# A change to a kernel

A Trainium2 kernel in raw Bass for eight cores. Each change is traced through the code before it is run; then its result is given, and at the end why.

## The inputs

From the reference program:

~~~python
D_MODEL = 2048
BATCH = 4
SEQ = 2048
DEPTH = 1
N_META = 16
S5_WIDTH = 1024
S5_GROUP = 16
S5_GROUPS = S5_WIDTH // S5_GROUP
S5_STATE = 64
N_DIR = 2
CONV_WIDTH = 1024
CONV_K = 3
FFN_HIDDEN = ((math.ceil(8 * D_MODEL / 3) + 255) // 256) * 256
IN_COLS = S5_WIDTH + 3 * CONV_WIDTH + 2 * D_MODEL
RMS_EPS = 1e-6
DT_MIN = 1e-3
DT_MAX = 1e-1
LAM_RE_MAX = -1e-4
kernel_name = 'hybrid_s5_shortconv_gated_encoder_block'
def setup_inputs(seed: int = 0) -> dict:
    key = jax.random.key(seed)
    ks = jax.random.split(key, 32)
    f32 = jnp.float32
    G, P, Q = S5_GROUPS, S5_STATE, S5_GROUP
    def nrm(k, shape, scale):
        return jax.random.normal(k, shape, f32) * scale
    x = nrm(ks[0], (BATCH, SEQ, D_MODEL), 1.0)
    meta = nrm(ks[1], (N_META, D_MODEL), 1.0)
    g_mix_pre = 1.0 + nrm(ks[2], (DEPTH, D_MODEL), 0.02)
    g_mix_post = 1.0 + nrm(ks[3], (DEPTH, D_MODEL), 0.02)
    g_ffn_pre = 1.0 + nrm(ks[4], (DEPTH, D_MODEL), 0.02)
    g_ffn_post = 1.0 + nrm(ks[5], (DEPTH, D_MODEL), 0.02)
    w_in = nrm(ks[6], (DEPTH, D_MODEL, IN_COLS), D_MODEL ** -0.5)
    gate_b = nrm(ks[7], (DEPTH, 2 * D_MODEL), 0.01)
    n_idx = jnp.arange(P, dtype=f32)
    lam_re = -0.5 + nrm(ks[8], (DEPTH, N_DIR, G, P), 0.01)
    lam_im = math.pi * n_idx + nrm(ks[9], (DEPTH, N_DIR, G, P), 0.01)
    log_dt = jax.random.uniform(ks[10], (DEPTH, N_DIR, G), f32,
                                math.log(DT_MIN), math.log(DT_MAX))
    b_re = nrm(ks[11], (DEPTH, N_DIR, G, P, Q), (2.0 * Q) ** -0.5)
    b_im = nrm(ks[12], (DEPTH, N_DIR, G, P, Q), (2.0 * Q) ** -0.5)
    c_re = nrm(ks[13], (DEPTH, N_DIR, G, Q, P), (2.0 * P) ** -0.5)
    c_im = nrm(ks[14], (DEPTH, N_DIR, G, Q, P), (2.0 * P) ** -0.5)
    d_skip = nrm(ks[15], (DEPTH, S5_WIDTH), 1.0)
    w_glu = nrm(ks[16], (DEPTH, S5_WIDTH, S5_WIDTH), S5_WIDTH ** -0.5)
    b_glu = nrm(ks[17], (DEPTH, S5_WIDTH), 0.01)
    w_s_up = nrm(ks[18], (DEPTH, S5_WIDTH, D_MODEL), S5_WIDTH ** -0.5)
    conv_w = nrm(ks[19], (DEPTH, CONV_K, CONV_WIDTH), CONV_K ** -0.5)
    conv_b = nrm(ks[20], (DEPTH, CONV_WIDTH), 0.01)
    w_c_up = nrm(ks[21], (DEPTH, CONV_WIDTH, D_MODEL), CONV_WIDTH ** -0.5)
    w_o = nrm(ks[22], (DEPTH, D_MODEL, D_MODEL), D_MODEL ** -0.5)
    w_ffn_in = nrm(ks[23], (DEPTH, D_MODEL, 2 * FFN_HIDDEN), D_MODEL ** -0.5)
    w_ffn_out = nrm(ks[24], (DEPTH, FFN_HIDDEN, D_MODEL), FFN_HIDDEN ** -0.5)
    return {'x': x, 'meta': meta, 'g_mix_pre': g_mix_pre, 'g_mix_post': g_mix_post,
            'g_ffn_pre': g_ffn_pre, 'g_ffn_post': g_ffn_post, 'w_in': w_in, 'gate_b': gate_b,
            'lam_re': lam_re, 'lam_im': lam_im, 'log_dt': log_dt, 'b_re': b_re, 'b_im': b_im,
            'c_re': c_re, 'c_im': c_im, 'd_skip': d_skip, 'w_glu': w_glu, 'b_glu': b_glu,
            'w_s_up': w_s_up, 'conv_w': conv_w, 'conv_b': conv_b, 'w_c_up': w_c_up,
            'w_o': w_o, 'w_ffn_in': w_ffn_in, 'w_ffn_out': w_ffn_out}
~~~

## The kernel

This version passes the check below. Parts that the changes do not touch are left out, as marked.

~~~python
import math
from contextlib import ExitStack
import numpy as np
import ml_dtypes
import concourse.bass as bass
import concourse.mybir as mybir
from concourse.ap import AP
from concourse.bass_utils import run_bass_kernel_spmd
F32 = mybir.dt.float32
BF16 = mybir.dt.bfloat16
I32 = mybir.dt.int32
ALU = mybir.AluOpType
AF = mybir.ActivationFunctionType
D = 2048
NTOK = 1024
NROW = 2080
NCH = 260
FFN = 5632
NFC = FFN // 128
TWO_PI = 2.0 * math.pi
SIN_S = 1.0 - 1e-5
MAGIC = 1.5 * 2.0 ** 23
NCORES = 8
LO = 16512
HI = 229376
NPOS = (130, 258)
HELD = (0, 2, 4)
LATE = (6, 8, 12, 14)
EARLY = (1, 3, 5, 7, 9, 10, 11, 13, 15)
TABLE_SET = {AF.Sqrt: "sqrt", AF.Exp: "exp", AF.Gelu_apprx_tanh: "gelu", AF.Sin: "silu", AF.Tanh: "silu", AF.Silu: "silu"}
def mk(v, dims, off=0):
    return AP(v.tensor, v.offset + off, [list(v.ap[0])] + [list(d) for d in dims])
class Op:
    def __init__(self, idx, eng, fns, cost, deps, prio, dma, slot, table, lag):
        self.idx, self.eng, self.fns, self.cost, self.deps = idx, eng, fns, cost, deps
        self.prio, self.dma, self.slot, self.table, self.lag = prio, dma, slot, table, lag
        self.is_output = False
class Sched:
    ENG = ("pe", "act", "dve", "pool", "sp")
    DMA_RATE = 330e3
    PIECE = 8
    BASE = {"A": 0, "S": 100000, "M": 300000}
    BASE_D = {"pe": 200000, "act": 50000, "dve": 50000, "pool": 50000, "sp": 50000}
    def __init__(self, nc, stack):
        self.nc, self.stack = nc, stack
        self.eng = {"pe": nc.tensor, "act": nc.scalar, "dve": nc.vector, "pool": nc.gpsimd, "sp": nc.sync}
        self.ops = []
        self.last_w, self.readers, self.seen = {}, {}, set()
        self.inherit, self.touch, self.tiles = {}, {}, []
        self.stream = "A"
        self.sub = None
    def tile(self, name, shape, dtype, addr):
        nbytes = int(np.prod(shape[1:])) * (2 if dtype == BF16 else 4)
        lo, hi = addr, addr + nbytes
        assert LO + hi <= HI, ("SBUF overflow", name, hi)
        assert name not in self.touch, name
        self.inherit[name] = [n for (n, a, b) in self.tiles if a < hi and lo < b]
        self.touch[name] = set()
        self.tiles.append((name, lo, hi))
        return self.nc.alloc_sbuf_tensor_at(name, list(shape), dtype, offset=LO + addr)
    def add(self, eng, fns, cost, reads, writes, dma=None, slot=None, table=None, lag=0.0, early=0):
        idx = len(self.ops)
        deps = set()
        for k in list(reads) + list(writes):
            tn = k[0] if isinstance(k, tuple) else k
            if k not in self.seen:
                self.seen.add(k)
                for n in self.inherit.get(tn, ()):
                    deps |= self.touch[n]
            if tn in self.touch:
                self.touch[tn].add(idx)
        for k in reads:
            if k in self.last_w:
                deps.add(self.last_w[k])
            if isinstance(k, tuple) and k[0] == "ps":
                for r in self.readers.get(k, ()):
                    if self.ops[r].eng != eng:
                        deps.add(r)
        for k in writes:
            rd = self.readers.get(k, ())
            deps.update(rd)
            if k in self.last_w and not rd:
                deps.add(self.last_w[k])
        for k in reads:
            self.readers.setdefault(k, []).append(idx)
        for k in writes:
            self.last_w[k] = idx
            self.readers[k] = []
        base = self.BASE_D[eng] if self.stream == "D" else self.BASE[self.stream]
        if eng == "pe" and self.stream == "S":
            base = -50000
        prio = ((base + self.sub if self.sub is not None else base) - early, idx)
        self.ops.append(Op(idx, eng, fns, cost, deps, prio, dma, slot, table, lag))
        return self.ops[-1]
    def order(self):
        n = len(self.ops)
        users = [[] for _ in range(n)]
        left = [0] * n
        for o in self.ops:
            left[o.idx] = len(o.deps)
            for d in o.deps:
                users[d].append(o.idx)
        ready = {e: [] for e in self.ENG}
        at = [0.0] * n
        end = [0.0] * n
        for o in self.ops:
            if left[o.idx] == 0:
                ready[o.eng].append(o.idx)
        free = {e: 0.0 for e in self.ENG}
        dma_free = 0.0
        table = None
        out = []
        self.start_at = at
        while len(out) < n:
            best = None
            for e in self.ENG:
                if not ready[e]:
                    continue
                t = max(free[e], min(at[i] for i in ready[e]))
                i = min((i for i in ready[e] if at[i] <= t + 0.09), key=lambda i: self.ops[i].prio)
                t = max(t, at[i])
                if best is None or t < best[0]:
                    best = (t, i, e)
            t, i, e = best
# ... lines 125 to 130 left out
            free[e] = t + cost
            if o.dma is not None:
                s = max(t + cost, dma_free)
                dma_free = s + o.dma / self.DMA_RATE
# ... lines 135 to 137 left out
            at[i] = t
            out.append(i)
            for u in users[i]:
                left[u] -= 1
                lat = 0.25 if self.ops[u].eng != e else 0.0 if e == "pe" else 0.08
                at[u] = max(at[u], end[i] + lat + self.ops[u].lag)
                if left[u] == 0:
                    ready[self.ops[u].eng].append(u)
        self.model_end = max(end)
        return out
    def emit(self):
        seq = self.order()
        sem = {e: self.stack.enter_context(self.nc.semaphore("s_" + e)) for e in self.ENG}
# ... lines 151 to 154 left out
        def wait(e, src, val):
            if src == e and e == "pe":
                return
            if src not in cnt:
                val = dcnt[src]
            if known[e].get(src, 0) >= val:
                return
            known[e][src] = val
            self.eng[e].wait_ge(sem[src] if src in cnt else dsem[src], val)
        for i in seq:
# ... lines 165 to 172 left out
            if o.dma is not None:
                if o.slot not in dsem:
                    dsem[o.slot] = self.stack.enter_context(self.nc.semaphore("d_" + o.slot))
                    dcnt[o.slot] = 0
                dcnt[o.slot] += 16
                o.fns[0](self.eng[o.eng]).then_inc(dsem[o.slot], 16)
                where[i] = (o.slot, dcnt[o.slot])
            else:
                for f in o.fns:
                    ins = f(self.eng[o.eng])
                cnt[o.eng] += 1
                ins.then_inc(sem[o.eng], 1)
                where[i] = (o.eng, cnt[o.eng])
        for o in self.ops:
            if o.is_output:
                wait("sp", o.slot, 16)
        self.n_sems = len(dsem) + len(cnt)
    def dma(self, q, out, in_, nbytes, slot, reads=(), writes=(), is_output=False, lag=0.0):
        o = self.add(q, [lambda e: e.dma_start(out=out, in_=in_)], 1.0 if q == "pool" else 0.4, reads, writes, dma=nbytes, slot=slot, lag=lag)
        o.is_output = is_output
    def mms(self, items, reads, writes, lag=0.0):
        def one(o, l, r, st, sp):
            return lambda e: e.matmul(o, lhsT=l, rhs=r, start=st, stop=sp)
        n = self.PIECE if self.stream == "D" else len(items)
        for i in range(0, len(items), n):
            part = items[i:i + n]
            self.add("pe", [one(*it[:5]) for it in part], sum(max(0.025, it[5] / 2400.0 + 0.0025) for it in part), reads, writes, lag=lag)
    def transposes(self, items, reads, writes, early=100000):
        def one(o, i, idn):
            return lambda e: e.transpose(out=o, in_=i, identity=idn)
        self.add("pe", [one(*it) for it in items], 0.08 * len(items), reads, writes, early=early)
    def act(self, out, in_, func, n, reads, writes, bias=0.0, scale=1.0, accum=None):
        ap = (not isinstance(bias, float)) + (not isinstance(scale, float))
        cost = 0.19 + 0.09 * ap + n / 1200.0 + (0.19 if accum is not None else 0.0)
        kw = {} if accum is None else {"accum_out": accum}
        if func == AF.Copy and isinstance(scale, float) and scale == 1.0:
            fn = lambda e: e.copy(out=out, in_=in_)
        elif isinstance(bias, float) and bias == 0.0:
            fn = lambda e: e.activation(out=out, in_=in_, func=func, scale=scale, **kw)
        else:
            fn = lambda e: e.activation(out=out, in_=in_, func=func, bias=bias, scale=scale, **kw)
        self.add("act", [fn], cost, reads, writes, table=TABLE_SET.get(func))
    def tt(self, out, a, b, op, n, reads, writes, f=1.0):
        self.add("dve", [lambda e: e.tensor_tensor(out=out, in0=a, in1=b, op=op)], (n * f + 151) / 960.0, reads, writes)
    def stt(self, out, in0, scalar, in1, op0, op1, n, reads, writes):
        self.add("dve", [lambda e: e.scalar_tensor_tensor(out=out, in0=in0, scalar=scalar, in1=in1, op0=op0, op1=op1)],
                 (n + 151) / 960.0, reads, writes)
    def ts(self, out, in0, s1, s2, op0, op1, n, reads, writes, f=0.5):
        if s2 is None:
            fn = lambda e: e.tensor_scalar(out=out, in0=in0, scalar1=s1, scalar2=None, op0=op0)
        else:
            fn = lambda e: e.tensor_scalar(out=out, in0=in0, scalar1=s1, scalar2=s2, op0=op0, op1=op1)
        self.add("dve", [fn], (n * f + 151) / 960.0, reads, writes)
    def scan(self, out, d0, d1, n, reads, writes):
        self.add("dve", [lambda e: e.tensor_tensor_scan(out=out, data0=d0, data1=d1, initial=0.0, op0=ALU.mult, op1=ALU.add)],
                 (2 * n + 151) / 960.0, reads, writes)
    def copy(self, out, in_, n, reads, writes, f=1.0):
        self.add("dve", [lambda e: e.tensor_copy(out=out, in_=in_)], (n * f + 151) / 960.0, reads, writes)
    def memset(self, out, val, reads, writes):
        self.add("dve", [lambda e: e.memset(out, val)], 0.07, reads, writes)
    def fill(self, out, val, reads, writes):
        self.add("pool", [lambda e: e.memset(out, val)], 0.15, reads, writes)
    def recip(self, out, in_, reads, writes):
        self.add("dve", [lambda e: e.reciprocal(out=out, in_=in_)], 0.17, reads, writes)
    def rsum(self, out, in_, reads, writes):
        self.add("dve", [lambda e: e.tensor_reduce(out=out, in_=in_, axis=mybir.AxisListType.X, op=ALU.add)], 0.17, reads, writes)
def build_nc():
    nc = bass.Bass("TRN2", target_bir_lowering=False)
    with ExitStack() as stack:
        S = Sched(nc, stack)
        _program(nc, S)
        S.emit()
    print("model", round(S.model_end, 1), "us,", S.n_sems, "semaphores")
    return nc
def _program(nc, S):
    def din(name, shape, dt=F32):
        return nc.dram_tensor(name, list(shape), dt, kind="ExternalInput").ap()
    def scratch(name, shape, dt):
        return nc.dram_tensor(name, list(shape), dt, kind="Internal").ap()
    xseq = din("xseq", [NROW, D])
    lam_d = din("lam", [128, 192])
    pB_d = din("pB", [8, 128, 512])
# ... lines 255 to 258 left out
    gains_d = din("gains", [4, 128, D])
# ... lines 260 to 266 left out
    out_d = nc.dram_tensor("out", [NTOK, D], F32, kind="ExternalOutput").ap()
# ... lines 268 to 270 left out
    gs_d = scratch("gs_d", [16, 128, NTOK], F32)
    hs_d = scratch("hs_d", [NTOK, D], F32)
    ps = [nc.alloc_psum_tensor("ps%d" % i, [128, 512], F32) for i in range(8)]
    pools = {"s": [0, 1, 2, 3], "a": [4, 5], "t": [6, 7], "d": [4, 5, 6, 7], "all": list(range(8))}
    rr = {"s": 0, "a": 0, "t": 0, "d": 0, "all": 0}
    def bank(p):
        i = pools[p][rr[p] % len(pools[p])]
        rr[p] += 1
        return ps[i], ("ps", i)
    def flat(ap):
        n = len(ap.ap) - 1
        names = "abcdef"[:n]
        return ap.rearrange("p " + " ".join(names) + " -> p (" + " ".join(names) + ")")
    cb = S.tile("cb", [128, 464], BF16, 0)
    kpos = S.tile("kpos", [128, 260], F32, 928)
    vecs = S.tile("vecs", [128, 136], F32, 1984)
    hb = S.tile("hb", [128, 40], F32, 2528)
    small = S.tile("small", [128, 64], F32, 2688)
# ... lines 289 to 292 left out
    V_GB, V_BGLU, V_CW, V_CB, V_DSK = 0, 32, 40, 64, 72
    hT = S.tile("hT", [128, 16, 1026], BF16, 3072)
    XIN = [S.tile("xin%d" % i, [128, D], F32, a) for i, a in enumerate((35904, 44096, 52288, 197248))]
    xslot = lambda i: i if i < 4 else (i - 4) % 3
    gpre = S.tile("gpre", [128, D], F32, 60480)
    XS = [S.tile("xs%d" % i, [128, D], BF16, 68672 + 4096 * i) for i in range(2)]
    slot_of = lambda i: (0, 1, 4, 5)[i % 4] if i < 9 else i % 2 if i < 14 else i % 4
    wus = S.tile("wus", [128, 8, 16, 128], BF16, 76864)
    XSE = [S.tile("xs%d" % (4 + i), [128, D], BF16, 109632 + 4096 * i) for i in range(2)]
    XS = dict(enumerate(XS + [None, None] + XSE))
    hTf = S.tile("hTf", [128, 16, 512], BF16, 109632)
    ubuf = S.tile("ubuf", [128, 8, 8, 130], BF16, 126016)
    uedge = S.tile("uedge", [128, 8, 32], BF16, 142656)
    hTe = S.tile("hTe", [128, 16, 32], BF16, 143168)
    tiles = [("own", t) for t in range(6)] + [("edge", 0)] + [("own", t) for t in range(6, 8)] + [("far", t) for t in range(8)]
    def load_x(i):
        kind, t = tiles[i]
        xb, key = XIN[xslot(i)], ("xin%d" % xslot(i),)
        slot = "xin%d" % xslot(i)
        if kind == "edge":
            S.dma("sp", xb[0:16, :], xseq[0:16, :], 131072, slot, writes=[key + (0,)])
            S.dma("sp", xb[16:32, :], xseq[NROW - 16:NROW, :], 131072, slot, writes=[key + (1,)])
        else:
            r0 = 16 + 128 * t + (1024 if kind == "far" else 0)
            for h in range(2 if i == 3 else 1):
                c = slice(1024 * h, 1024 * h + 1024) if i == 3 else slice(0, D)
                S.dma("sp", xb[:, c], xseq[r0:r0 + 128, c], 524288 if i == 3 else 1048576, slot + "h" * h, writes=[key + (h,)] if i == 3 else [key + (0,), key + (1,)])
    g96 = S.tile("g96", [128, 128], F32, 208320)
    gpt = S.tile("gpt", [128, 128], BF16, 208832)
    expo = S.tile("expo", [128, 18 * 64], F32, 159808)
    lam = S.tile("lam_s", [128, 192], F32, 207552)
# ... lines 324 to 330 left out
    GP = [("gpt", q) for q in range(3)]
# ... lines 332 to 343 left out
    GPRE = [("gpre", w) for w in range(4)]
# ... lines 345 to 349 left out
    def norm(i):
        kind, t = tiles[i]
        P = 32 if kind == "edge" else 128
        xb, xk = XIN[xslot(i)], [("xin%d" % xslot(i), 0), ("xin%d" % xslot(i), 1)]
# ... lines 354 to 362 left out
        S.act(sc, sc, AF.Sqrt, 1, [ck], [ck], bias=1e-6, scale=1.0 / D)
# ... lines 364 to 396 left out
    def uproj(src, keys, j0, nj, far):
        off = 0 if far else 2
        for m in range(8):
            pb, pk = bank("a")
            w = 128 * nj
            S.mms([(pb[:, 0:w], wus[:, m, k, :], src[:, k, :], k == 0, k == 15, w) for k in range(16)],
                  [("wus", m)] + keys, [pk])
            S.act(ubuf[:, m, j0:j0 + nj, off:off + 128], pb[:, 0:w].rearrange("p (j n) -> p j n", j=nj), AF.Copy, w,
                  [pk], [("ubuf", m, j0 // 2 + q) for q in range(nj // 2)])
            if j0 + nj == 8:
                uout(m, far)
    def uout(m, far):
        S.dma("act", u_d[far, m], flat(ubuf[:, m, :, :]), 266240, "uo%d%d" % (far, m), reads=[("ubuf", m, q) for q in range(5)],
              writes=[("u_d", m, far)])
    def uedge_copy(far):
        src = mk(uedge[:], [[32, 8], [1, 8], [8, 2]], off=16 * far)
        dst = mk(ubuf[:], [[1040, 8], [130, 8], [1, 2]], off=128 * far)
        S.copy(dst, src, 128, ["uedge"], [("ubuf", m, 4) for m in range(8)])
# ... lines 415 to 440 left out
    S.stream = "S"
    for (dst, src, n, name) in ((lam, lam_d, 98304, "lam_s"), (vecs, vecs_d, 69632, "vecs"), (kpos, cf_d, 133120, "kpos")):
        S.dma("sp", dst[:], src, n, name, reads=[("small", 5)], writes=[name])
    tbK = S.tile("tbK", [128, 2, 18 * 64], F32, 146496)
    wtab = S.tile("wtab", [128, 2, 8 * 64], F32, 155712)
    sm = S.tile("sm", [128, 12, 64], F32, 208320)
    TT = [S.tile("tt%d" % i, [128, 18 * 64], F32, 172672 + 4608 * i) for i in range(6)]
    qi = S.tile("qi", [128, 18 * 64], I32, 172672 + 4608 * 6)
# ... lines 449 to 452 left out
    LRE, LIM, LDT = lam[:, 0:64], lam[:, 64:128], lam[:, 128:192]
    (s_lr, s_dt, s_ldt, s_th, s_zr, s_zi, s_den, s_t1, s_t2, s_t3, s_rho, s_phi) = range(12)
    def sv(i):
        return sm[:, i, :]
    def sk(i):
        return ("sm", i)
    NT = 18 * 64
    def range_reduce(r, x, q, n, keys):
        rk, xk, qk = keys
        S.ts(q, x, 1.0 / TWO_PI, None, ALU.mult, None, n, [xk], [qk])
        S.stt(r, q, -TWO_PI, x, ALU.mult, ALU.add, n, [qk, xk], [rk])
# ... lines 464 to 470 left out
    K_ = ["tt%d" % i for i in range(6)]
# ... lines 472 to 475 left out
    S.act(SS, T1, AF.Sin, NT, [K_[4]], [K_[2]], scale=SIN_S)
    S.act(T2, T1, AF.Abs, NT, [K_[4]], [K_[5]])
    S.act(CC, T2, AF.Sin, NT, [K_[5], ("small", 63)], [K_[3]], bias=halfpi, scale=-SIN_S)
    ARE, AIM = tbK[:, 0, :], tbK[:, 1, :]
# ... lines 480 to 500 left out
    WR, WI = wtab[:, 0, :], wtab[:, 1, :]
# ... lines 502 to 507 left out
    ASUM, WSUM = ARE[:, 512:1024], AIM[:, 512:1024]
# ... lines 509 to 515 left out
    S.stream = "A"
    for i in range(2, 4):
        XS[i] = S.tile("xs%d" % i, [128, D], BF16, 189056 + 4096 * i)
    for i in range(7, len(tiles)):
        stage_a(i)
    S.stream = "S"
    PT = S.tile("ptmp", [128, 2, 1024], F32, 159808)
    Wt = S.tile("Wt", [128, 2, 8, 128], BF16, 168000)
    M1 = [S.tile("M1_%d" % i, [128, 2, 8, 128], BF16, 172672 + 4096 * i) for i in range(2)]
    Mst = [S.tile("Mst%d" % i, [128, 2, 2, 4, 128], BF16, 180864 + 4096 * i) for i in range(2)]
    Vst = [S.tile("Vst%d" % i, [128, 2, 2, 4, 128], BF16, 189056 + 4096 * i) for i in range(2)]
    tA = S.tile("trA", [128, 1032], F32, 197248)
    tB = S.tile("trB", [128, 1032], F32, 201376)
    bsum = S.tile("bsum", [128, 2, 128], F32, 211392)
    PB = [S.tile("pB0", [128, 4, 128], F32, 205504), S.tile("pB1", [128, 4, 128], F32, 144192)]
    def prep1(b):
        p = b % 2
        pB, pk = PB[p], "pB%d" % p
# ... lines 534 to 542 left out
        BR, BI, CR, CI = range(4)
# ... lines 544 to 548 left out
        cs = lambda i: mk(bsum[:, i, :], [[16, 8], [0, 8], [1, 16]])
# ... lines 550 to 559 left out
    def prep2(b):
        p = b % 2
        WK = [("Wt", 0), ("Wt", 1)]
        MK = [("M1_%d" % p, 0), ("M1_%d" % p, 1)]
# ... lines 564 to 591 left out
    UB = [S.tile("Ub%d" % i, [128, 8, NCH], BF16, 57408 + 4160 * i) for i in range(2)]
    Xt = S.tile("Xt", [128, 2064], F32, 82112)
    Pt = S.tile("Pt", [128, 2064], F32, 82112 + 8256)
    Qt = S.tile("Qt", [128, 2064], F32, 82112 + 16512)
    CO = [S.tile("CO0", [128, 520], F32, 106880), S.tile("CO1", [128, 1032], F32, 108960)]
    SN = [S.tile("SN0", [128, 1040], F32, 113088), S.tile("SN1", [128, 2064], F32, 117248)]
    RH = [S.tile("RH0", [128, 520], F32, 125504), S.tile("RH1", [128, 1032], F32, 127584)]
    Gt = S.tile("Gt", [128, 2, 2, 4, 128], BF16, 131712)
    yt = S.tile("yt", [128, 8, 128], F32, 135808)
    GO = [S.tile("go%d" % i, [128, 8, 128], BF16, 139904 + 2048 * i) for i in range(2)]
    def load_u(b):
        ub = UB[b % 2]
        for far in range(2):
            for j in range(8):
                src = u_d[far, b].rearrange("(g c) (j n) -> j c g n", g=8, j=8)[j]
                S.dma("sp", ub[16 * j:16 * j + 16, :, 130 * far:130 * far + 130], src, 33280, "ub%d%d" % (far, b % 2), reads=[("u_d", b, far)],
                      writes=[("Ub%d" % (b % 2), j, far)])
    def ukeys(b):
        return [("Ub%d" % (b % 2), j, far) for j in range(8) for far in range(2)]
    def trig(b, d):
        NP = NPOS[d]
        W = 4 * NP
# ... lines 614 to 616 left out
        TK = [("trA", gq) for gq in range(4)]
# ... lines 618 to 626 left out
    def scan_stage(b, d):
        p = b % 2
        NP = NPOS[d]
        W = 4 * NP
# ... lines 631 to 643 left out
        XK = [("Xt", ri, gq) for ri in range(2) for gq in range(4)]
        PK = [("Pt", 0), ("Pt", 1)]
        SK = [("SN%d" % d, 0), ("SN%d" % d, 1)]
# ... lines 647 to 655 left out
        cs = mk(CO[d][:], [[0, 2], [NP, 4], [1, 128]], off=k0)
# ... lines 657 to 692 left out
    S.sub = 0
    prep1(0)
    prep2(0)
    S.sub = 9
# ... lines 697 to 700 left out
        S.sub = 10 * (b + 1)
# ... lines 702 to 712 left out
    S.sub = None
    S.stream = "D"
    WR_ = [S.tile("wr%d" % i, [128, 16, 128], BF16, 35904 + 4096 * i) for i in range(3)]
    xcs = S.tile("xcs", [128, 1280], F32, 48192)
    vv = S.tile("vv", [128, NTOK], F32, 53312)
    cv = S.tile("cv", [128, 8, NTOK], BF16, 65728)
    ring = [0]
    def wload(src, k=16):
        i = ring[0] % 3
        ring[0] += 1
        S.dma("pool", flat(WR_[i][:, 0:k, :]), src, k * 65536, "wr%d" % i, writes=[("wr%d" % i,)])
        return WR_[i], ("wr%d" % i,)
    HT = [("hT", t, h) for t in range(8) for h in range(2)]
    HALO = [("hT", 8), ("hT", 9)]
    S3 = [(0, 342), (342, 684), (684, 1026)]
    def xmap(lo, hi):
        if hi <= 1024:
            return [(lo, hi)]
        return [(lo, 1024), (1024, 1026)]
    for j in range(8):
# ... lines 733 to 746 left out
        ZK = [("xcs", lo, a) for (lo, hi) in S3 for (a, z) in xmap(lo, hi)]
        S.act(xcs[:, 1:128], xcs[:, 1024:1151], AF.Copy, 127, ZK, [("xcs", "lo")])
        S.act(xcs[:, 1152:1279], xcs[:, 129:256], AF.Copy, 127, ZK, [("xcs", "hi")])
        ZK += [("xcs", "lo"), ("xcs", "hi")]
        w0, w1, w2 = [vecs[:, V_CW + 8 * q + j:V_CW + 8 * q + j + 1] for q in range(3)]
        cbias = vecs[:, V_CB + j:V_CB + j + 1]
        wb, wk = wload(w_in[16 + j])
        S.act(vv[:], xcs[:, 128:1152], AF.Identity, NTOK, ZK + ["vecs"], ["vv"], bias=cbias, scale=w1)
        S.stt(vv[:], xcs[:, 0:1024], w0, vv[:], ALU.mult, ALU.add, NTOK, ZK + ["vv", "vecs"], ["vv"])
        S.stt(vv[:], xcs[:, 256:1280], w2, vv[:], ALU.mult, ALU.add, NTOK, ZK + ["vv", "vecs"], ["vv"])
        for blk in range(2):
            cs = slice(512 * blk, 512 * blk + 512)
            pb, pk = bank("d")
            S.mms([(pb[:, 0:512], wb[:, k, :], hT[:, k, cs], k == 0, k == 15, 512) for k in range(16)], [wk] + HT, [pk])
            S.tt(cv[:, j, cs], pb[:], vv[:, cs], ALU.mult, 512, [pk, "vv"], [("cv", j, blk)])
    CV = [[("cv", j, blk) for j in range(8)] for blk in range(2)]
    TC = [S.tile("tc%d" % i, [128, 512], F32, 48192 + 2048 * i) for i in range(2)]
    YS = [S.tile("ys%d" % i, [128, 512], F32, 52352 + 2048 * i) for i in range(2)]
    KEEP = list(zip(TC + YS, ("tc0", "tc1", "ys0", "ys1")))
    for m in range(16):
        wc, wck = wload(w_c_up[m], 8)
        wg, wgk = wload(w_in[48 + m])
        for blk in range(2):
            cs = slice(512 * blk, 512 * blk + 512)
            pc, pck = bank("d")
            S.mms([(pc[:], wc[:, k, :], cv[:, k, cs], k == 0, k == 7, 512) for k in range(8)], [wck] + CV[blk], [pck])
            pg, pgk = bank("d")
            S.mms([(pg[:], wg[:, k, :], hT[:, k, cs], k == 0, k == 15, 512) for k in range(16)], [wgk] + HT, [pgk])
            kt, kk = KEEP[(2 * m + blk) % 4]
            S.act(kt[:], pg[:], AF.Tanh, 512, [pgk, "hb"], [kk], bias=hb[:, 16 + m:17 + m], scale=0.5)
            S.stt(kt[:], kt[:], 1.0, pc[:], ALU.add, ALU.mult, 512, [kk, pck], [kk])
            S.dma("sp", yc_d[m][:, cs], kt[:], 262144, kk, reads=[kk], writes=[("yc_d", m, blk)], lag=2.0)
    for e, m in enumerate(EARLY):
        wg, wgk = wload(w_in[32 + m])
        for blk in range(2):
            cs = slice(512 * blk, 512 * blk + 512)
            pg, pgk = bank("d")
            S.mms([(pg[:], wg[:, k, :], hT[:, k, cs], k == 0, k == 15, 512) for k in range(16)], [wgk] + HT, [pgk])
            kt, kk = KEEP[(2 * e + blk) % 4]
            S.act(kt[:], pg[:], AF.Tanh, 512, [pgk, "hb"], [kk], bias=hb[:, m:m + 1], scale=0.5)
            S.dma("sp", gs_d[m][:, cs], kt[:], 262144, kk, reads=[kk], writes=[("gs_d", m, blk)], lag=2.0)
    HOLD = [S.tile("hold%d" % i, [128, 512], F32, 65728 + 2048 * i if i < 4 else 207040 + 2048 * (i - 4)) for i in range(6)]
    for h, m in enumerate(HELD):
        wg, wgk = wload(w_in[32 + m])
        for blk in range(2):
            cs = slice(512 * blk, 512 * blk + 512)
            pg, pgk = bank("d")
            S.mms([(pg[:], wg[:, k, :], hT[:, k, cs], k == 0, k == 15, 512) for k in range(16)], [wgk] + HT, [pgk])
            S.act(HOLD[2 * h + blk][:], pg[:], AF.Tanh, 512, [pgk, "hb"], ["hold%d" % (2 * h + blk)], bias=hb[:, m:m + 1], scale=0.5)
    S.stream = "M"
    wgl = S.tile("wgl", [128, 8, 1024], BF16, 144000)
    for kq in range(4):
        S.dma("pool", flat(wgl[:, 2 * kq:2 * kq + 2, :]), w_glu[:, 2048 * kq:2048 * kq + 2048], 1048576, "wgl%d" % kq,
              reads=[("gs_d", EARLY[kq + 2], 0)], writes=[("wgl", kq)])
    gT = S.tile("gT", [128, 8, 8, 128], BF16, 160384)
    for b in range(8):
        for g8 in range(8):
            src = g_d[b].rearrange("(i c) (g n) -> g c i n", i=8, g=8)[g8]
            q = "sp" if b < 7 else ("sp", "act", "pool")[g8 % 3]
            S.dma(q, gT[16 * g8:16 * g8 + 16, b, :, :], src, 32768, "gT%d%s" % (b, q), reads=[("g_d", b)], writes=[("gT", b, g8)])
    GK = [("gT", b, g8) for b in range(8) for g8 in range(8)]
    g3 = S.tile("g3", [128, 8, NTOK], BF16, 180416)
    YR = [S.tile("yr%d" % i, [128, 512], F32, 196800 + 2048 * i) for i in range(5)]
    WS = [S.tile("ws%d" % i, [128, 8, 128], BF16, 35904 + 2048 * i) for i in range(5)]
    WG = [S.tile("wg%d" % i, [128, 16, 128], BF16, 46144 + 4096 * i) for i in range(2)]
    TS = [S.tile("tsm%d" % i, [128, 512], F32, 54336 + 2048 * i) for i in range(4)]
    mgd = S.tile("mgd", [128, 16, NTOK], BF16, 82112)
    GS = [S.tile("gs%d" % i, [128, NTOK], F32, 164032 + 4096 * i) for i in range(2)]
    gT2 = gT[:].rearrange("p b i n -> p b (i n)")
    WK = [("wgl", kq) for kq in range(4)]
    def glu(m, blk, pb, pk, ks):
        S.mms([(pb[:], wgl[:, k, 128 * m:128 * m + 128], gT2[:, k, 512 * blk:512 * blk + 512], k == 0, k == 7, 512) for k in ks],
              WK + [("gT", k, g8) for k in ks for g8 in range(8)], [pk])
    first = {}
    for q, i in enumerate((4, 5, 6, 7, 0, 1, 2, 3)):
        first[q] = (ps[i], ("ps", i))
        glu(q // 2, q % 2, *first[q], range(6))
    for m in range(8):
        for blk in range(2):
# ... lines 826 to 832 left out
            S.act(TS[ti][:], pb[:], AF.Tanh, 512, [pk, "hb"], ["tsm%d" % ti], bias=hb[:, 32 + m:33 + m], scale=0.5)
            S.stt(g3[:, m, 512 * blk:512 * blk + 512], TS[ti][:], 1.0, gT2[:, m, 512 * blk:512 * blk + 512], ALU.add, ALU.mult, 512,
                  ["tsm%d" % ti] + GK, [("g3", m, blk)])
    G3 = [("g3", m, blk) for m in range(8) for blk in range(2)]
    for m in range(16):
        wi, gi = m % 5, LATE.index(m) % 2 if m in LATE else 0
        late = [("gT", 7, g8) for g8 in range(8)]
        S.dma("pool", flat(WS[wi][:]), w_s_up[m], 524288, "ws%d" % wi, reads=late if 2 <= m < 5 else [], writes=["ws%d" % wi])
        if m in EARLY:
            ei = EARLY.index(m) % 2
            gs, gk = GS[ei], ("gs%d" % ei,)
            S.dma("sp", gs[:], gs_d[m], 524288, "gs%d" % ei, reads=[("gs_d", m, 0), ("gs_d", m, 1)], writes=[gk])
        elif m in LATE:
            S.dma("pool", flat(WG[gi][:]), w_in[32 + m], 1048576, "wg%d" % gi, reads=late if m in LATE[:2] else [], writes=["wg%d" % gi])
        for blk in range(2):
            yi = (2 * m + blk) % 5
            S.dma("sp", YR[yi][:], yc_d[m][:, 512 * blk:512 * blk + 512], 262144, "yr%d" % yi, reads=[("yc_d", m, blk)], writes=["yr%d" % yi])
        for blk in range(2):
            cs = slice(512 * blk, 512 * blk + 512)
            ti = (2 * m + blk) % 4
            t, tk = TS[ti], "tsm%d" % ti
            if m in EARLY:
                src, sk_ = gs[:, cs], gk
            elif m in HELD:
                hi = 2 * HELD.index(m) + blk
                src, sk_ = HOLD[hi][:], "hold%d" % hi
            else:
                pg, pgk = bank("all")
                S.mms([(pg[:], WG[gi][:, k, :], hT[:, k, cs], k == 0, k == 15, 512) for k in range(16)], ["wg%d" % gi] + HT, [pgk])
                S.act(t[:], pg[:], AF.Tanh, 512, [pgk, "hb"], [tk], bias=hb[:, m:m + 1], scale=0.5)
                src, sk_ = t[:], tk
            pc, pck = bank("all")
            S.mms([(pc[:], WS[wi][:, k, :], g3[:, k, cs], k == 0, k == 7, 512) for k in range(8)], ["ws%d" % wi] + G3, [pck])
            S.stt(t[:], src, 1.0, pc[:], ALU.add, ALU.mult, 512, [sk_, pck], [tk])
            yi = (2 * m + blk) % 5
            S.stt(mgd[:, m, cs], t[:], 0.5, YR[yi][:], ALU.mult, ALU.add, 512, [tk, "yr%d" % yi], [("mgd", m, blk)])
    at_wo = lambda q: (73920, 78016, 65728, 69824)[q] if q < 4 else 114880 + 4096 * (q - 4)
    WO = [S.tile("wo%d" % q, [128, 4, 512], BF16, at_wo(q)) for q in range(16)]
    for nb in range(4):
        for kq in range(4):
            q = 4 * nb + kq
            after = ([("gs_d", EARLY[-3 + min(kq, 1)], 1)], [("g3", kq, 0)], [("mgd", 12 + kq, 0)], [("mgd", 15, 1)])[nb]
            S.dma("pool", flat(WO[q][:]), w_o[nb][:, 2048 * kq:2048 * kq + 2048], 1048576, "wo%d" % q, reads=after, writes=["wo%d" % q])
    gpost = S.tile("gpost", [128, D], F32, 164032)
    gfpre = S.tile("gfpre", [128, D], F32, 172224)
    S.dma("sp", gpost[:], gains_d[1], 1048576, "gpost", writes=["gpost"])
    S.dma("sp", gfpre[:], gains_d[2], 1048576, "gfpre", reads=[("mgd", 15, 0)], writes=["gfpre"])
    OS = [S.tile("os%d" % i, [128, D], F32, a) for i, a in enumerate((180416, 188608, 56384, 35904, 44096))]
    xr = S.tile("xr", [128, D], F32, 196800)
    XG = [S.tile("xg%d" % i, [128, D], BF16, a) for i, a in enumerate((204992, 52288))]
    hN = S.tile("hN", [128, 16, NTOK], BF16, 3072)
    ssq = S.tile("ssq", [128, 48], F32, 209088)
    sg = S.tile("sg", [128, 32], F32, 209280)
    sqo = S.tile("sqo", [128, 512], BF16, 209408)
    def rnorm(dst, dk, src, srck, bias):
        S.act(dst, src, AF.Sqrt, 1, srck, [dk], bias=bias, scale=1.0 / D)
        S.recip(dst, dst, [dk], [dk])
    def project(t, nb):
        os_, ok = OS[t % 5], "os%d" % (t % 5)
        pb, pk = bank("all")
        S.mms([(pb[:], mgd[:, k, 128 * t:128 * t + 128], WO[4 * nb + k // 4][:, k % 4, :], k == 0, k == 15, 512) for k in range(16)],
              ["wo%d" % (4 * nb + kq) for kq in range(4)] + [("mgd", m, t // 4) for m in range(16)], [pk])
        S.act(sqo[:], pb[:], AF.Square, 512, [pk], ["sqo", ("ssq", t, nb)], accum=ssq[:, 4 * t + nb:4 * t + nb + 1])
        S.tt(os_[:, 512 * nb:512 * nb + 512], pb[:], gpost[:, 512 * nb:512 * nb + 512], ALU.mult, 512, [pk, "gpost"], [(ok, nb)])
    def load_r(t):
        for h in range(2):
            hc = slice(1024 * h, 1024 * h + 1024)
            S.dma("sp", xr[:, hc], xseq[16 + 128 * t:144 + 128 * t, hc], 524288, "xr%d" % h, writes=[("xr", h)])
    load_r(0)
    def finish(t):
        os_, ok = OS[t % 5], "os%d" % (t % 5)
        xg, xk = XG[(t + 1) % 2], "xg%d" % ((t + 1) % 2)
        OK = [(ok, nb) for nb in range(4)]
        r1, r1k = sg[:, 2 * t:2 * t + 1], ("sg", 2 * t)
        r2, r2k = sg[:, 2 * t + 1:2 * t + 2], ("sg", 2 * t + 1)
        S.rsum(r1, ssq[:, 4 * t:4 * t + 4], [("ssq", t, nb) for nb in range(4)], [r1k])
        rnorm(r1, r1k, r1, [r1k], 4e-6)
        for h in range(2):
            hc = slice(1024 * h, 1024 * h + 1024)
            S.stt(os_[:, hc], os_[:, hc], r1, xr[:, hc], ALU.mult, ALU.add, 1024, OK[2 * h:2 * h + 2] + [r1k, ("xr", h)], OK[2 * h:2 * h + 2])
        if t + 1 < 8:
            load_r(t + 1)
        S.dma("sp", hs_d[128 * t:128 * t + 128, :], os_[:], 1048576, ok, reads=OK, writes=[("hs_d", t)])
        S.act(xg[:], os_[:], AF.Square, D, OK, [xk, r2k], accum=r2)
        rnorm(r2, r2k, r2, [r2k], 1e-6)
        S.stt(xg[:], os_[:], r2, gfpre[:], ALU.mult, ALU.mult, D, OK + [r2k, "gfpre"], [xk])
        for h in range(2):
            pb, pk = bank("all")
            pv = pb[:].bitcast(BF16)
            S.transposes([(pv[:, k * 128:(k + 1) * 128], xg[:, (8 * h + k) * 128:(8 * h + k + 1) * 128], identb) for k in range(8)],
                         [xk, "cb"], [pk], early=0)
            src = pv.rearrange("p (a b) -> p a b", a=8)
            dst = hN[:, 8 * h:8 * h + 8, 128 * t:128 * t + 128]
            if h == 0:
                S.act(dst, src, AF.Copy, 1024, [pk], [("hN", t, h)])
            else:
                S.copy(dst, src, 1024, [pk], [("hN", t, h)], f=0.5)
    for nb in range(4):
        for t in range(5):
            project(t, nb)
    for t in range(8):
        if t >= 3 and t + 2 < 8:
            for nb in range(4):
                project(t + 2, nb)
        finish(t)
    WF = [S.tile("wf%d" % i, [128, 16, 128], BF16, 35904 + 4096 * i) for i in range(5)]
    SG = [S.tile("sgt%d" % i, [128, 512], F32, 56384 + 2048 * i) for i in range(4)]
    agr = S.tile("agr", [128, NFC, NTOK], BF16, 64576)
    fr = [0]
    def fload(src):
        i = fr[0] % 5
        fr[0] += 1
        S.dma("pool", flat(WF[i][:]), src, 1048576, "wf%d" % i, writes=[("wf%d" % i,)])
        return WF[i], ("wf%d" % i,)
    HN = [[("hN", t, h) for t in range(4 * blk, 4 * blk + 4) for h in range(2)] for blk in range(2)]
    for mi in range(NFC):
        wg, wgk = fload(w_fi[mi])
        wu, wuk = fload(w_fi[NFC + mi])
        for blk in range(2):
            cs = slice(512 * blk, 512 * blk + 512)
            pg, pgk = bank("all")
            S.mms([(pg[:], wg[:, k, :], hN[:, k, cs], k == 0, k == 15, 512) for k in range(16)], [wgk] + HN[blk], [pgk])
            pu, puk = bank("all")
            S.mms([(pu[:], wu[:, k, :], hN[:, k, cs], k == 0, k == 15, 512) for k in range(16)], [wuk] + HN[blk], [puk])
            ti = (2 * mi + blk) % 4
            S.act(SG[ti][:], pg[:], AF.Silu, 512, [pgk], ["sgt%d" % ti])
            S.tt(agr[:, mi, cs], pu[:], SG[ti][:], ALU.mult, 512, [puk, "sgt%d" % ti], [("agr", mi, blk)])
    WFO = [S.tile("wfo%d" % i, [128, 11, 512], BF16, 154688 + 11264 * i) for i in range(4)]
    gp2a = S.tile("gp2a", [128, 1536], F32, 199744)
    gp2b = S.tile("gp2b", [128, 512], F32, 205888)
    S.dma("sp", gp2a[:], gains_d[3][:, 0:1536], 786432, "gp2a", writes=["gp2a"])
    S.dma("sp", gp2b[:], gains_d[3][:, 1536:2048], 262144, "gp2b", writes=["gp2b"])
    facc = S.tile("facc", [128, 8, 1536], F32, 3072)
    HSA = [S.tile("hsa0", [128, 1536], F32, 52224), None]
    HSB = [S.tile("hsb0", [128, 512], F32, 58368), S.tile("hsb1", [128, 512], F32, 209280)]
    STG = [S.tile("stg%d" % i, [128, 512], F32, 60416 + 2048 * i) for i in range(2)]
    fs = S.tile("fs", [128, 48], F32, 208000)
    sqj = S.tile("sqj", [128, 512], BF16, 208256)
    def evac(t, nb, pb, pk):
        S.act(sqj[:], pb[:], AF.Square, 512, [pk], ["sqj", ("fs", t, nb)], accum=fs[:, 4 * t + nb:4 * t + nb + 1])
        if nb < 3:
            S.tt(facc[:, t, 512 * nb:512 * nb + 512], pb[:], gp2a[:, 512 * nb:512 * nb + 512], ALU.mult, 512, [pk, "gp2a"], [("facc", t, nb)])
        else:
            S.tt(STG[t % 2][:], pb[:], gp2b[:], ALU.mult, 512, [pk, "gp2b"], ["stg%d" % (t % 2)])
    def fomm(t, kc, pb, pk):
        S.mms([(pb[:], agr[:, 11 * kc + k, 128 * t:128 * t + 128], WFO[kc][:, k, :], kc == 0 and k == 0, kc == 3 and k == 10, 512)
               for k in range(11)], [("wfo%d" % kc,)] + [("agr", 11 * kc + k, t // 4) for k in range(11)], [pk])
    for nb in range(4):
        for kc in range(4):
            S.dma("pool", flat(WFO[kc][:]), w_fo[4 * kc + nb], 11 * 262144, "wfo%d" % kc,
                  reads=[("agr", 14 + 6 * kc, 0)] if nb == 0 else [], writes=[("wfo%d" % kc,)])
            if nb == 3:
                continue
            if kc == 0:
                bs = [(ps[t], ("ps", t)) for t in range(8)]
            for t in range(8):
                fomm(t, kc, *bs[t])
                if kc == 3:
                    evac(t, nb, *bs[t])
    HSA[1] = S.tile("hsa1", [128, 1536], F32, 199744)
    def load_h(t):
        i = t % 2
        S.dma("sp", HSA[i][:], hs_d[128 * t:128 * t + 128, 0:1536], 786432, "hsa%d" % i, reads=[("hs_d", t)], writes=["hsa%d" % i])
        S.dma("sp", HSB[i][:], hs_d[128 * t:128 * t + 128, 1536:2048], 262144, "hsb%d" % i, reads=[("hs_d", t)], writes=["hsb%d" % i])
    load_h(0)
    load_h(1)
    for t in range(8):
        i = t % 2
        pb, pk = ps[t], ("ps", t)
# ... lines 1002 to 1004 left out
        r, rk = fs[:, 32 + t:33 + t], ("fs", 32 + t)
        S.rsum(r, fs[:, 4 * t:4 * t + 4], [("fs", t, nb) for nb in range(4)], [rk])
        rnorm(r, rk, r, [rk], 1e-6)
        rows = slice(128 * t, 128 * t + 128)
        for c in range(3 if t == 7 else 1):
            lo, hi = (512 * c, 512 * c + 512) if t == 7 else (0, 1536)
            FK = [("facc", t, nb) for nb in range(lo // 512, hi // 512)]
# ... lines 1012 to 1018 left out
def _consts():
    r = np.arange(128)
    ii, jj = r[:, None] // 16, r[None, :] // 16
    cb = np.zeros((128, 464), np.float32)
    cb[:, 0:128] = np.eye(128)
    for p in (0, 64, 96):
        cb[p:p + 16, 128:144] = np.eye(16)
    cb[:, 144:208] = np.concatenate([np.eye(64), np.eye(64)], 0)
    cb[:, 208:336] = (jj >= ii)
    cb[:, 336:464] = (ii >= jj)
    cf = np.arange(NCH, dtype=np.float32)
    return np.ascontiguousarray(np.broadcast_to(cf[None, :], (128, NCH))), cb.astype(ml_dtypes.bfloat16)
def _blocks(w, n):
    k, c = w.shape[0] // 128, w.shape[1] // n
    return np.ascontiguousarray(np.asarray(w).reshape(k, 128, c, n).transpose(2, 1, 0, 3)).reshape(c, 128, k * n)
def _core_inputs(inp, b, half, shared):
# ... lines 1035 to 1039 left out
        xseq = np.concatenate([meta, perm(x[:1024]), perm(x[1024:]), z16], 0)
        od = (0, 1)
    else:
        xseq = np.concatenate([z16, perm(x[1024:][::-1]), perm(x[:1024][::-1]), meta[::-1]], 0)
# ... lines 1044 to 1046 left out
    src = [np.asarray(inp[k])[0] for k in ("lam_re", "lam_im", "log_dt", "b_re", "b_im", "c_re", "c_im")]
# ... lines 1048 to 1059 left out
    def fm(v):
        return np.asarray(v, np.float32).reshape(-1, 128).T
# ... lines 1062 to 1070 left out
    vecs[:, 72:136] = np.tile(np.asarray(inp["d_skip"][0]).reshape(64, 16).T, (8, 1))
# ... lines 1072 to 1074 left out
_NC_CACHE = {}
# ... lines 1076 to 1104 left out
~~~

## The check

Each version is built for the chip and then run in the instruction-level simulator with its race detector on. The run must end, and the outputs must be finite and agree with the reference within bounds. A version can fail by a data race, a semaphore race, a deadlock, NaN or inf, wrong values, a read of memory that it has not written, or a refusal by the build. The simulator fills memory that was never written with NaN and refuses most reads of bytes that still belong to an earlier tile.

## Change 1, to the kernel above

~~~diff
--- before.py
+++ after.py
@@ -24,6 +24,7 @@
 LO = 16512
 HI = 229376
 NPOS = (130, 258)
+FLIPPED = 8
 HELD = (0, 2, 4)
 LATE = (6, 8, 12, 14)
 EARLY = (1, 3, 5, 7, 9, 10, 11, 13, 15)
@@ -49,14 +50,20 @@
         self.inherit, self.touch, self.tiles = {}, {}, []
         self.stream = "A"
         self.sub = None
-    def tile(self, name, shape, dtype, addr):
+    def region(self, name, lo, hi):
+        self.inherit[name] = [n for (n, a, b) in self.tiles if a < hi and lo < b]
+        self.touch[name] = set()
+        self.tiles.append((name, lo, hi))
+    def tile(self, name, shape, dtype, addr, parts=None):
         nbytes = int(np.prod(shape[1:])) * (2 if dtype == BF16 else 4)
         lo, hi = addr, addr + nbytes
         assert LO + hi <= HI, ("SBUF overflow", name, hi)
         assert name not in self.touch, name
-        self.inherit[name] = [n for (n, a, b) in self.tiles if a < hi and lo < b]
-        self.touch[name] = set()
-        self.tiles.append((name, lo, hi))
+        if parts is None:
+            self.region(name, lo, hi)
+        else:
+            for i in range(parts[1]):
+                self.region("%s%d" % (parts[0], i), lo + i * nbytes // parts[1], lo + (i + 1) * nbytes // parts[1])
         return self.nc.alloc_sbuf_tensor_at(name, list(shape), dtype, offset=LO + addr)
     def add(self, eng, fns, cost, reads, writes, dma=None, slot=None, table=None, lag=0.0, early=0):
         idx = len(self.ops)
@@ -190,6 +197,8 @@
     def dma(self, q, out, in_, nbytes, slot, reads=(), writes=(), is_output=False, lag=0.0):
         o = self.add(q, [lambda e: e.dma_start(out=out, in_=in_)], 1.0 if q == "pool" else 0.4, reads, writes, dma=nbytes, slot=slot, lag=lag)
         o.is_output = is_output
+    def flip(self, out, in_, nbytes, slot, reads, writes):
+        self.add("sp", [lambda e: e.dma_start(out=out, in_=in_, transpose=True)], 0.4, reads, writes, dma=1.5 * nbytes, slot=slot)
     def mms(self, items, reads, writes, lag=0.0):
         def one(o, l, r, st, sp):
             return lambda e: e.matmul(o, lhsT=l, rhs=r, start=st, stop=sp)
@@ -810,7 +819,7 @@
     WS = [S.tile("ws%d" % i, [128, 8, 128], BF16, 35904 + 2048 * i) for i in range(5)]
     WG = [S.tile("wg%d" % i, [128, 16, 128], BF16, 46144 + 4096 * i) for i in range(2)]
     TS = [S.tile("tsm%d" % i, [128, 512], F32, 54336 + 2048 * i) for i in range(4)]
-    mgd = S.tile("mgd", [128, 16, NTOK], BF16, 82112)
+    mgd = S.tile("mgd", [128, 8, 16, 128], BF16, 82112, parts=("mg", 8))
     GS = [S.tile("gs%d" % i, [128, NTOK], F32, 164032 + 4096 * i) for i in range(2)]
     gT2 = gT[:].rearrange("p b i n -> p b (i n)")
     WK = [("wgl", kq) for kq in range(4)]
@@ -865,21 +874,23 @@
             S.mms([(pc[:], WS[wi][:, k, :], g3[:, k, cs], k == 0, k == 7, 512) for k in range(8)], ["ws%d" % wi] + G3, [pck])
             S.stt(t[:], src, 1.0, pc[:], ALU.add, ALU.mult, 512, [sk_, pck], [tk])
             yi = (2 * m + blk) % 5
-            S.stt(mgd[:, m, cs], t[:], 0.5, YR[yi][:], ALU.mult, ALU.add, 512, [tk, "yr%d" % yi], [("mgd", m, blk)])
+            four = lambda v: v.rearrange("p (a n) -> p a n", a=4)
+            S.stt(mgd[:, 4 * blk:4 * blk + 4, m, :], four(t[:]), 0.5, four(YR[yi][:]), ALU.mult, ALU.add, 512, [tk, "yr%d" % yi],
+                  [("mg%d" % (4 * blk + i), m) for i in range(4)])
     at_wo = lambda q: (73920, 78016, 65728, 69824)[q] if q < 4 else 114880 + 4096 * (q - 4)
     WO = [S.tile("wo%d" % q, [128, 4, 512], BF16, at_wo(q)) for q in range(16)]
     for nb in range(4):
         for kq in range(4):
             q = 4 * nb + kq
-            after = ([("gs_d", EARLY[-3 + min(kq, 1)], 1)], [("g3", kq, 0)], [("mgd", 12 + kq, 0)], [("mgd", 15, 1)])[nb]
+            after = ([("gs_d", EARLY[-3 + min(kq, 1)], 1)], [("g3", kq, 0)], [("mg0", 12 + kq)], [("mg4", 15)])[nb]
             S.dma("pool", flat(WO[q][:]), w_o[nb][:, 2048 * kq:2048 * kq + 2048], 1048576, "wo%d" % q, reads=after, writes=["wo%d" % q])
     gpost = S.tile("gpost", [128, D], F32, 164032)
     gfpre = S.tile("gfpre", [128, D], F32, 172224)
     S.dma("sp", gpost[:], gains_d[1], 1048576, "gpost", writes=["gpost"])
-    S.dma("sp", gfpre[:], gains_d[2], 1048576, "gfpre", reads=[("mgd", 15, 0)], writes=["gfpre"])
+    S.dma("sp", gfpre[:], gains_d[2], 1048576, "gfpre", reads=[("mg0", 15)], writes=["gfpre"])
     OS = [S.tile("os%d" % i, [128, D], F32, a) for i, a in enumerate((180416, 188608, 56384, 35904, 44096))]
-    xr = S.tile("xr", [128, D], F32, 196800)
-    XG = [S.tile("xg%d" % i, [128, D], BF16, a) for i, a in enumerate((204992, 52288))]
+    XR = [S.tile("xr%d" % i, [128, D], F32, a) for i, a in enumerate((196800, 82112))]
+    XG = [S.tile("xg%d" % i, [128, D], BF16, a) for i, a in enumerate((204992, 52288, 98496))]
     hN = S.tile("hN", [128, 16, NTOK], BF16, 3072)
     ssq = S.tile("ssq", [128, 48], F32, 209088)
     sg = S.tile("sg", [128, 32], F32, 209280)
@@ -888,20 +899,23 @@
         S.act(dst, src, AF.Sqrt, 1, srck, [dk], bias=bias, scale=1.0 / D)
         S.recip(dst, dst, [dk], [dk])
     def project(t, nb):
-        os_, ok = OS[t % 5], "os%d" % (t % 5)
+        oi = 3 if t == 7 else t % 5
+        os_, ok = OS[oi], "os%d" % oi
         pb, pk = bank("all")
-        S.mms([(pb[:], mgd[:, k, 128 * t:128 * t + 128], WO[4 * nb + k // 4][:, k % 4, :], k == 0, k == 15, 512) for k in range(16)],
-              ["wo%d" % (4 * nb + kq) for kq in range(4)] + [("mgd", m, t // 4) for m in range(16)], [pk])
+        S.mms([(pb[:], mgd[:, t, k, :], WO[4 * nb + k // 4][:, k % 4, :], k == 0, k == 15, 512) for k in range(16)],
+              ["wo%d" % (4 * nb + kq) for kq in range(4)] + [("mg%d" % t, m) for m in range(16)], [pk])
         S.act(sqo[:], pb[:], AF.Square, 512, [pk], ["sqo", ("ssq", t, nb)], accum=ssq[:, 4 * t + nb:4 * t + nb + 1])
         S.tt(os_[:, 512 * nb:512 * nb + 512], pb[:], gpost[:, 512 * nb:512 * nb + 512], ALU.mult, 512, [pk, "gpost"], [(ok, nb)])
     def load_r(t):
         for h in range(2):
             hc = slice(1024 * h, 1024 * h + 1024)
-            S.dma("sp", xr[:, hc], xseq[16 + 128 * t:144 + 128 * t, hc], 524288, "xr%d" % h, writes=[("xr", h)])
+            S.dma("sp", XR[t % 2][:, hc], xseq[16 + 128 * t:144 + 128 * t, hc], 524288, "xr%d%d" % (t % 2, h), writes=[("xr%d" % (t % 2), h)])
     load_r(0)
     def finish(t):
-        os_, ok = OS[t % 5], "os%d" % (t % 5)
-        xg, xk = XG[(t + 1) % 2], "xg%d" % ((t + 1) % 2)
+        oi = 3 if t == 7 else t % 5
+        os_, ok = OS[oi], "os%d" % oi
+        xi = (1, 0, 1, 0, 2, 1, 0, 2)[t]
+        xg, xk = XG[xi], "xg%d" % xi
         OK = [(ok, nb) for nb in range(4)]
         r1, r1k = sg[:, 2 * t:2 * t + 1], ("sg", 2 * t)
         r2, r2k = sg[:, 2 * t + 1:2 * t + 2], ("sg", 2 * t + 1)
@@ -909,13 +923,16 @@
         rnorm(r1, r1k, r1, [r1k], 4e-6)
         for h in range(2):
             hc = slice(1024 * h, 1024 * h + 1024)
-            S.stt(os_[:, hc], os_[:, hc], r1, xr[:, hc], ALU.mult, ALU.add, 1024, OK[2 * h:2 * h + 2] + [r1k, ("xr", h)], OK[2 * h:2 * h + 2])
-        if t + 1 < 8:
-            load_r(t + 1)
+            S.stt(os_[:, hc], os_[:, hc], r1, XR[t % 2][:, hc], ALU.mult, ALU.add, 1024, OK[2 * h:2 * h + 2] + [r1k, ("xr%d" % (t % 2), h)], OK[2 * h:2 * h + 2])
+        if t + 2 < 8:
+            load_r(t + 2)
         S.dma("sp", hs_d[128 * t:128 * t + 128, :], os_[:], 1048576, ok, reads=OK, writes=[("hs_d", t)])
         S.act(xg[:], os_[:], AF.Square, D, OK, [xk, r2k], accum=r2)
         rnorm(r2, r2k, r2, [r2k], 1e-6)
         S.stt(xg[:], os_[:], r2, gfpre[:], ALU.mult, ALU.mult, D, OK + [r2k, "gfpre"], [xk])
+        if t < FLIPPED:
+            S.flip(hN[:, :, 128 * t:128 * t + 128], xg[:], 524288, xk, [xk], [("hN", t, 0), ("hN", t, 1)])
+            return
         for h in range(2):
             pb, pk = bank("all")
             pv = pb[:].bitcast(BF16)
@@ -930,19 +947,21 @@
     for nb in range(4):
         for t in range(5):
             project(t, nb)
+    load_r(1)
     for t in range(8):
         if t >= 3 and t + 2 < 8:
             for nb in range(4):
                 project(t + 2, nb)
         finish(t)
-    WF = [S.tile("wf%d" % i, [128, 16, 128], BF16, 35904 + 4096 * i) for i in range(5)]
+    WF = [S.tile("wf%d" % i, [128, 16, 128], BF16, a) for i, a in enumerate((52288, 35904, 40000, 44096, 48192, 90304, 94400, 164032, 168128))]
     SG = [S.tile("sgt%d" % i, [128, 512], F32, 56384 + 2048 * i) for i in range(4)]
     agr = S.tile("agr", [128, NFC, NTOK], BF16, 64576)
     fr = [0]
     def fload(src):
-        i = fr[0] % 5
+        n = fr[0]
+        i = (5, 6, 3, 4, 7, 8)[n] if n < 6 else (n - 6) % 5
         fr[0] += 1
-        S.dma("pool", flat(WF[i][:]), src, 1048576, "wf%d" % i, writes=[("wf%d" % i,)])
+        S.dma("pool", flat(WF[i][:]), src, 1048576, "wf%d" % i, reads=[("hN", 2, 0)] if n < 6 else [], writes=[("wf%d" % i,)])
         return WF[i], ("wf%d" % i,)
     HN = [[("hN", t, h) for t in range(4 * blk, 4 * blk + 4) for h in range(2)] for blk in range(2)]
     for mi in range(NFC):
~~~

### Trace

1. The hunks in order:
- Constant `FLIPPED = 8`.
- `tile` gains `parts`, and `region` registers named byte ranges.
- New `flip`: an SP DMA with `transpose=True`.
- `mgd` becomes `[128, 8, 16, 128]` with regions `mg0..mg7`, and its writer, the `after` list and the `gfpre` key follow.
- `xr` becomes `XR[0..1]` (196800, 82112). `XG` gains a third buffer at 98496.
- `project` and `finish`: tile 7 uses `os3`, `xi` is a table, and `load_r` runs two ahead.
- Every t < 8 flips instead of using PE transposes and two copies.
- `load_r(1)` is placed after the first projections.
- `WF` has nine buffers. `fload` uses (5,6,3,4,7,8) first, then modulo 5, with a read of `("hN", 2, 0)`.

2. Regions. `nbytes` of `mgd` is 8*16*128*2 = 32768, the old size. Each part is 4096 bytes: mg0 at 82112..86208, mg1 to 90304, mg2 to 94400, mg3 to 98496, mg4 to 102592, mg7 to 114880. Part t holds `mgd[:, t, :, :]`, 16*128*2 bytes at offset 4096*t, so names and bytes agree. With `parts` set, no region named `mgd` exists. Is that name still used as a key? The writer, `project`, `after` and `gfpre` are the printed uses, and all are renamed. Each region inherits the older tiles under it through `self.inherit[name]`, so the first write of `("mg5", m)` still waits for the scan buffers there.

3. Writer of `mgd`. For m=0, blk=0, the output is `mgd[:, 0:4, 0, :]`, shape [128,4,128] with step 2048 elements. Inputs are `four(t[:])` and `four(YR[yi][:])`, also [128,4,128]. Keys are mg0..mg3 with m=0. For m=15, blk=1, the output is `mgd[:, 4:8, 15, :]` with keys mg4..mg7. Token 512*blk+128*a+n lands in part 4*blk+a at column n. `project(t)` reads `mgd[:, t, k, :]`, shape [128,128], with all sixteen keys `("mg%d" % t, m)`. For t=6 these come from blk=1 and a=2, tokens 768..895, which equals 128*6. Both inputs are fp32 SBUF and the output is bf16 SBUF on VectorE. Values and dependencies match.

4. The `after` keys. `("mg0", 12+kq)` and `("mg4", 15)` are written by the loop before the WO loads are added, so `last_w` holds them. WO tiles end at 82112 or start at 114880, outside `mgd`.

5. Does `xr1` at 82112..90304 overwrite live mg0 or mg1? It inherits both, but touches are collected only when its key is first seen. `load_r(1)` follows the loop that records `project(t, nb)` for t=0..4, so every reader of mg0 and mg1 is in `touch`. Later projections are t=5,6,7 and read mg5..mg7. The second half has its own key and collects the same set. Had this call stood beside `load_r(0)`, the readers would be missing; its place closes the question.

6. XR reuse. `finish(0)` reads XR[0], then `load_r(2)` writes `("xr0", h)` and depends on those reads. `finish(1)` reads XR[1], then loads 3. `finish(5)` loads 7 and `finish(6)` loads nothing. Tile 7 reads XR[1], holding rows of t=7. Slots are `xr00, xr01, xr10, xr11`; each later DMA on a slot waits through the stt for the previous DMA, so its increments never mix in flight.

7. `xg2` at 98496..102592 is exactly mg4. It is first written in `finish(4)`, after `project(4)` was recorded. Table (1,0,1,0,2,1,0,2): xg1 serves t=0,2,5, xg0 serves 1,3,6, xg2 serves 4,7. The Square act in t=2 writes xg1 and has the flip of t=0 among `readers`, so it waits for that slot's full count. The Trainium skill's DMA page says only the full 16 means landed; `dcnt[o.slot] += 16` keeps that, with one flip per slot in flight.

8. OS. `project(7)` writes os3, and `finish(7)` also selects 3. It is issued at t=5, after `finish(3)`; its write depends on the stt, Square and hs_d store readers of os3. Tiles 5 and 6 use os0 and os1 after finishes 0 and 1. The os3 store slot sees t=3 complete before t=7 through the same edge.

9. The flip. Input is xg [128,2048] bf16, output `hN[:, :, 128t:128t+128]`, [128,16,128]. The wanted map is hN[p,k,n] = xg[n,128k+p], what the sixteen removed PE transposes made. Reading the 2048 transposed rows as k blocks of 128 partitions gives that map. Whether the builder folds it so is not printed. The Trainium skill's DMA transpose constraints are HWDGE, SBUF destination, 2-byte dtype, partitions a multiple of 16, 32-byte alignment. The engine is `sp`. Physical starts are hN 16512+3072=19584=32*612, with steps of 256 bytes for t; xg0 221504=32*6922; xg1 68800=32*2150; xg2 115008=32*3594. Sixteen runs of 256 bytes per partition stay within hN, which ends at 35840.

10. Two transposing streams in flight would corrupt. All printed flips are issued from SP, thus one stream, and no printed DMA transposes on ACT or Pool. No remote writes appear either.

11. hN ordering. The flip writes both `("hN", t, 0)` and `("hN", t, 1)`, the keys FFN matmuls read in `HN`. Their first sighting inherits hT, whose last readers are the LATE gate matmuls, recorded earlier. The return skips both PE pieces, the ACT copy and the DVE copy; each hN consumer now waits on the xg slot semaphore instead.

12. WF buffers. wf5 (90304..98496 with wf6) covers mg2 and mg3, all recorded. wf7 and wf8 (164032..172224) cover `gpost`, whose last read is in `project(7)`, also recorded. wf3 and wf4 cover os4, used by t=4; wf0 covers xg1; wf1 and wf2 cover os3 with `finish(7)` recorded. Sequence: n=0..5 gives 5,6,3,4,7,8, then 0,1,2,3,4,0. wf3 at n=9 depends on mi=1's readers. The read `("hN", 2, 0)` has its flip as writer.

13. Does agr (64576..154688) overwrite wf5 while mi=0, blk=1 still reads it? `("agr", 0, 0)` collects touches before the blk=1 matmuls are added. But its bytes are 64576..65600. wf5 and wf6 occupy agr chunks (90304-64576)/2048 = 12.56 to 16.56, so mi=12..16; those keys are first seen with every wf5/wf6 reader recorded. The other way round, wf5's load precedes all of them. XR1 and xg2 are inherited likewise, as are mg5..mg7.

14. Later tiles: wfo0 and wfo1 cover wf7 and wf8 and inherit them; facc and hsa0 inherit the moved wf0..wf4. SG now lies only over os2, used by t=2. No address passes the former top.

15. Deadlock and semaphores. Dependencies always point to earlier ops, and `order` emits only ready ones, so each queue follows one topological order. About nine semaphores are added; the printed slots are roughly a hundred, below the 256 on the core, of which some are reserved. Parts of `order` and `emit` are left out.

16. No fault follows from these steps. The riskiest access is the three-dimensional transposing DMA, whose shape handling by the builder is unseen; its chip constraints hold by step 9. Among memory reuses the riskiest is `xr1` over mg0/mg1, closed by `load_r(1)` after the projection loop. The forecast is a pass, with the remaining doubt on a build refusal or a different layout for the flip.

Verdict before the run: it passes the check (chance of passing: 77 in 100).

### Result

The version passed the check. It also gave the right result on a Trainium2 chip.

## Why change 1 passed

A near version failed with a data race:

~~~text
RaceCondition: Single-core race (core 0)
WRITE(xr1_169) without proper synchronization with prior op READ(mgd_142) which is PE instruction #4897, but this WRITE is only synchronized with PE instructions through #4896. The current op is SDMA packets on HWDGE queue of SP (qSPDynamicHW) engines 0,1,2,3,4,5,6,7,8,9,10,11,12,13,14,15 (#322 on engine 0).
Prior Instruction I-8864 :  PE Matmult out=[dt.float32@ps0_set:[[512, 128], [1, 512]]] in=[dt.bfloat16@wo0_145_set:[[2048, 128], [1, 512]], dt.bfloat16@mgd_142_set:[[16384, 128], [1, 128]]] start_tensor_calc=True stop_tensor_calc=False tile_size=(128, 128) tile_position=(0, 0) 
[cut]
~~~

From that version to this one:

~~~diff
--- before.py
+++ after.py
@@ -912,5 +912,4 @@
             S.dma("sp", XR[t % 2][:, hc], xseq[16 + 128 * t:144 + 128 * t, hc], 524288, "xr%d%d" % (t % 2, h), writes=[("xr%d" % (t % 2), h)])
     load_r(0)
-    load_r(1)
     def finish(t):
         oi = 3 if t == 7 else t % 5
@@ -949,4 +948,5 @@
         for t in range(5):
             project(t, nb)
+    load_r(1)
     for t in range(8):
         if t >= 3 and t + 2 < 8:
~~~

The easiest place to break was `xr1` at 82112..90304, laid over mg0 and mg1 (82112..86208 and 86208..90304). `add` draws cross-tile dependencies only when a key is first seen: `deps |= self.touch[n]` collects the accesses recorded so far, and a reader recorded later gets no edge to that key. The new `load_r(1)` stands after the loop that records `project(t, nb)` for t = 0..4, so the first writes of `("xr1", 0)` and `("xr1", 1)` collect every matmul that reads mg0 and mg1. Later projections read only mg5..mg7.

In the near version the call stood beside `load_r(0)`, before any projection. `touch` then held the VectorE writers of mg0 and mg1 but no matmul. Its message fits: the `xr1` write is synchronized with PE through #4896, while PE #4897 still reads `mgd`. That matmul has `start_tensor_calc=True` and reads `wo0`, which is k = 0 of a projection with nb = 0; t = 0 is likely. Only the call's place differs.

The deciding rule is in the code; the message confirms it. The Trainium skill's overview adds that engines run in parallel and are ordered only by semaphores, so the same overlap could harm a chip; the near version on a chip is not run.

The trace in hindsight. The forecast was right. Step 5 decided it: it located the reuse of mg0 and mg1, closed it with the place of `load_r(1)`, and named the very position that fails in the near version. One sentence of step 14 is too narrow: SG (56384..64576) lies over os2 but also over older tiles such as tsm1..tsm3 (56384..62528); it inherits them too and their accesses are all recorded before it, so nothing follows from it. Step 9 left open how the builder folds the [128, 2048] input into a [128, 16, 128] output, a guess at builder behaviour. The check's pass settles it for the simulator, and the correct chip result settles it for the chip. Step 15 rested partly on the left-out lines of `order` and `emit`; the completed runs settle the doubt about a hang.

To carry over. When a hand-placed buffer is moved over a live tile and dependencies are collected at a key's first use, check that every reader of the old tile under those bytes is recorded before the first write of the new key, prefetches above all.
